# A change to a kernel

A Trainium2 kernel in raw Bass. Each change is traced through the code before it is run; then its result is given, and at the end why.

## The inputs

From the reference program:

~~~python
D_MODEL = 1024
BATCH = 1
SEQ = 128
DEPTH = 4
DEC_BATCH = 1
DEC_SEQ = 512
PAST_LEN = 128
GRID_W = 64
N_MIXERS = 3
N_ATTN_LAYERS = (DEPTH + 2) // 3
N_RWKV_LAYERS = (DEPTH + 1) // 3
N_POOL_LAYERS = DEPTH // 3
MLA_HEADS = 16
Q_LORA_RANK = 384
KV_LORA_RANK = 256
QK_NOPE_DIM = 64
QK_ROPE_DIM = 32
V_HEAD_DIM = 64
ROPE_THETA = 10000.0
Q_BLOCK = 128
RWKV_HEAD = 64
RWKV_HEADS = D_MODEL // RWKV_HEAD
DECAY_LORA = 64
AAA_LORA = 64
GATE_LORA = 128
RWKV_GN_EPS = 64e-5
POOL_WINDOWS = (2, 4, 8, 16)
POOL_GROUP = D_MODEL // len(POOL_WINDOWS)
D_FF = -(-8 * D_MODEL // (3 * 256)) * 256
ALPHA = (2 * DEPTH) ** 0.25
BETA = (8 * DEPTH) ** -0.25
LN_EPS = 1e-5
RMS_EPS = 1e-6
kernel_name = 'hybrid_mla_rwkv7_pool_diffusion_step'
~~~

The reference program's inputs, by name, type and shape:

~~~text
x_prompt: float32 [1, 128, 1024]
x_sample: float32 [1, 512, 1024]
cache_ckv: float32 [1, 2, 128, 256]
cache_kpe: float32 [1, 2, 128, 32]
state_wkv: float32 [1, 1, 2, 16, 64, 64]
c: float32 [1, 1024]
c_ctx: float32 [1024]
ada_w: float32 [4, 1024, 6144]
ada_b: float32 [4, 6144]
ln_g: float32 [4, 2, 1024]
ln_b: float32 [4, 2, 1024]
ffn_wg: float32 [4, 1024, 2816]
ffn_wu: float32 [4, 1024, 2816]
ffn_wd: float32 [4, 2816, 1024]
mla_wq_a: float32 [2, 1024, 384]
mla_q_norm: float32 [2, 384]
mla_wq_b: float32 [2, 384, 1536]
mla_wkv_a: float32 [2, 1024, 288]
mla_kv_norm: float32 [2, 256]
mla_wkv_b: float32 [2, 256, 2048]
mla_wo: float32 [2, 1024, 1024]
rwkv_mu: float32 [1, 6, 1024]
rwkv_wr: float32 [1, 1024, 1024]
rwkv_wk: float32 [1, 1024, 1024]
rwkv_wv: float32 [1, 1024, 1024]
rwkv_w0: float32 [1, 2, 1024]
rwkv_w1: float32 [1, 2, 1024, 64]
rwkv_w2: float32 [1, 2, 64, 1024]
rwkv_a0: float32 [1, 2, 1024]
rwkv_a1: float32 [1, 2, 1024, 64]
rwkv_a2: float32 [1, 2, 64, 1024]
rwkv_g1: float32 [1, 1024, 128]
rwkv_g2: float32 [1, 128, 1024]
rwkv_k_k: float32 [1, 1024]
rwkv_k_a: float32 [1, 1024]
rwkv_r_k: float32 [1, 16, 64]
rwkv_lnx_g: float32 [1, 1024]
rwkv_lnx_b: float32 [1, 1024]
rwkv_wo: float32 [1, 1024, 1024]
pool_w: float32 [1, 4, 256, 256]
pool_scale: float32 [1, 1024]
~~~

## The kernel

This version passes the check below. Parts that the changes do not touch are left out, as marked.

~~~python
from collections import namedtuple
from contextlib import ExitStack
import numpy as np
import concourse.bass as bass
from concourse import mybir
F32 = mybir.dt.float32
F32R = mybir.dt.float32r
U32 = mybir.dt.uint32
ALU = mybir.AluOpType
ACT = mybir.ActivationFunctionType
AX = mybir.AxisListType
P = 128
D = 1024
KD = D // P
TS, TP = 512, 128
T = TS + TP
HT = T // 2
DEPTH = 4
PAST = 128
GRID_W = 64
HEADS = 16
# ... lines 22 to 31 left out
NCH = TS // P + 1
KEYS = PAST + T
OUT_BUFFERS = 4
CH = 8
RAW, RS = 3, 4
MIXER = [i % 3 for i in range(DEPTH)]
ADA_SLOTS, ADA_SPLITS = 4, 3
ADA_UNITS = 24
# ... lines 40 to 48 stand in the diff
USED_BASE = [LATE_STEPS + _n for _n in UNIT_BASE]
RED_BASE = [ADA_LATE + _n // 2 for _n in UNIT_BASE]
_UP = {**{_f: (_f,) for _f in range(10)}, **{_f: (_f + 2,) for _f in range(12, 20)}}
# ... lines 52 to 60 left out
CK = 64
NC = T // CK
# ... lines 63 to 73 left out
C_MLA_IN, C_MLA_V, C_MLA_HEADS, C_OUT = 6, 2, HEADS // 2, KD
C_RWKV_LORA, C_RWKV_UP, C_RWKV_RKV = 3, 5, 24
C_POOL = 2
HEADS_AT = C_MLA_IN + C_MLA_V
HEADS_AHEAD = 2
BLOCKS = 10
C_FFN = (NF * 2 * KD + NF * KD) // CH
C_MIX = [C_MLA_IN + C_MLA_V + C_MLA_HEADS + C_OUT, C_RWKV_LORA + C_RWKV_UP + C_RWKV_RKV + C_OUT, C_POOL]
# ... lines 82 to 84 left out
NCHUNK = LAYER_BASE[-1]
# ... lines 86 to 93 left out
class Chain:
    def __init__(self, eng, sem):
        self.eng, self.sem, self.n, self.loop = eng, sem, 0, None
    def enter(self, i, per):
        self.loop, self.start = (i, per), self.n
    def leave(self, iters):
        i, per = self.loop
        assert self.n - self.start == per, (self.n - self.start, per)
        self.n, self.loop = self.start + per * iters, None
    def __call__(self, ins):
        self.n += 1
        ins.then_inc(self.sem, 1)
        self.eng.wait_ge(self.sem, self.n if self.loop is None else self.loop[0] * self.loop[1] + self.n)
# ... lines 107 to 119 left out
FILLS = (("z0", -2), ("z1", -2), ("A0", 2), ("A1", 2), ("A2", 2), ("bonus", 2), ("norm", 3), ("spread0", 3), ("spread1", 3),
         ("V", 1), ("W", 1), ("X", 1))
OPENING = {-1: (("A0", 2), ("A1", 2), ("A2", 2), ("V", 1), ("W", 1), ("X", 1)),
# ... lines 123 to 126 left out
MLA_IN = (3, 4, 5, 0, 1, 2)
# ... lines 128 to 133 left out
def rwkv_chunks():
# ... lines 135 to 161 left out
    for t0 in range(0, len(tiles), CH):
        runs = []
        for c, k in tiles[t0:t0 + CH]:
# ... lines 165 to 170 left out
class Weights:
# ... lines 172 to 176 left out
    def leave(self, iters):
        i, per = self.loop
        assert self.tile - self.start == per * CH
        self.tile, self.loop = self.start + per * iters * CH, None
    def next(self, n=1):
        c, k = divmod(self.tile, CH)
# ... lines 183 to 193 left out
def build(nc, a, o):
    ctx = ExitStack()
    with ctx:
        def sb(name, shape, dt=F32, st=None):
            return (st or ctx).enter_context(nc.sbuf_tensor(name, shape, dt))
        def sem(name):
            return ctx.enter_context(nc.semaphore(name))
# ... lines 201 to 203 left out
        raw = sb("w_raw", [P, RAW, CH * P])
# ... lines 205 to 209 left out
        sc_c = sb("silu_c", [P, KD, 2])
# ... lines 211 to 227 left out
        PIECES = ((0, 0, HT, 0), (1, 0, TS - HT, 0), (1, TS - HT, HT, 1))
        w_land = [sem(f"w_land{i}") for i in range(RAW)]
        w_split = sem("w_split")
        w_hi_done = sem("w_hi_done")
        w_used = sem("w_used")
        w_part = [sem(f"w_part{i}") for i in range(RAW)]
        chain_dve, chain_act, chain_pool = sem("chain_dve"), sem("chain_act"), sem("chain_pool")
        stage_end = sem("stage_end")
# ... lines 236 to 242 stand in the diff
            pass
        def scope(fill):
            m = M()
            with ExitStack() as st:
                fill(m, lambda n, s, dt=F32: sb(n, s, dt, st))
            return m
        def f_ada(m, g):
            m.rows = g("ada_rows", [4, 6 * D])
            m.hi, m.lo = ([g(f"ada_{n}{i}", [P, 4, 512], F32R) for i in range(ADA_SPLITS)] for n in ("hi", "lo"))
            m.ring = [g(f"ada_ring{i}", [P, 4, 512]) for i in range(ADA_SLOTS)]
        def f_late(m, g):
# ... lines 254 to 261 stand in the diff
                m.t32 = g(f"f_t32{L}", [P, 2, T])
                m.part, m.owed = m.t32[:, 0, 0:ADA_UNITS // 2 * 32], m.t32[:, 1, 0:OWED // 2 * 32]
                m.sil, m.a32 = g(f"f_sil{L}", [P, 2, T]), g(f"f_a32{L}", [P, 2, T])
                m.ahi, m.alo = g(f"f_ahi{L}", [P, FHALF[0], T], F32R), g(f"f_alo{L}", [P, FHALF[0], T], F32R)
                m.unit = [g(f"f_unit{L}{i}", [P, 4, 512]) for i in range(2)]
                m.acc = g(f"f_acc{L}", [P, 2, 512])
            return f
        def f_ln(t):
            def f(m, g):
                g(f"ln_gap{t}", [P, (KD if t % 2 else 2 * KD) * T])
                m.X, m.S = g(f"ln_X{t}", [P, 3, T]), g(f"ln_S{t}", [P, 5, T])
                m.diag = [m.X[:, n, :] for n in range(2)]
            return f
        def f_mla(L):
            def f(m, g):
# ... lines 277 to 280 left out
                m.khi, m.klo = g(f"m_khi{L}", [P, 2, KEYS], F32R), g(f"m_klo{L}", [P, 2, KEYS], F32R)
                m.K = g(f"m_K{L}", [P, 2, KEYS])
                m.V = g(f"m_V{L}", [P, 6, D])
                with ExitStack() as e:
                    h = lambda n, s, dt=F32: sb(n, s, dt, e)
                    m.q32 = h(f"m_q32{L}", [P, 3, T])
                    m.c32 = h(f"m_c32{L}", [P, 2, KEYS])
# ... lines 288 to 293 left out
                m.O = g(f"m_O{L}", [P, T])
                m.diag = g(f"m_diag{L}", [P, BLOCKS, P])
                m.neg = g(f"m_neg{L}", [P, 2])
# ... lines 297 to 303 stand in the diff
            m.hset = [(g(f"r_hhi{i}", [P, KD, T], F32R), g(f"r_hlo{i}", [P, KD, T], F32R)) for i in range(2)]
            m.t32 = g("r_t32", [P, 2, T])
            m.xx = g("r_xx", [P, KD, T])
            m.o32 = g("r_o32", [P, OUT_BUFFERS, T])
            m.act32 = g("r_act", [P, T])
        def f_rwb(m, g):
# ... lines 310 to 313 left out
            flat = lambda t: t.rearrange("p a t -> p (a t)").rearrange("p (c a t) -> p c a t", c=NC, a=2)
            m.AR, m.BT, m.KT = ([None] * 3 for _ in range(3))
            m.AR[0] = [flat(x[:, 2 * d:2 * d + 2, :]) for d in range(2)]
# ... lines 317 to 366 left out
            m.hp = g("p_hp", [P, 2, T + 64])
            m.b = g("p_b", [P, 2, T + 64])
            m.cnt = g("p_cnt", [P, 4, T])
# ... lines 370 to 376 stand in the diff
        m_rwa, m_rwc, m_pool = scope(f_rwa), scope(f_rwc), scope(f_pool)
        r_d = nc.dram_tensor("r_scratch", (KD, P, T), F32, kind="Internal").ap()
        k_d = nc.dram_tensor("k_scratch", (KD, P, T), F32, kind="Internal").ap()
        v_d = nc.dram_tensor("v_scratch", (NCH, P, D), F32, kind="Internal").ap()
# ... lines 381 to 386 left out
        def sems(tag, names):
            return namedtuple("Sems", names)(*[sem(f"{tag}_{n}") for n in names.split()])
# ... lines 389 to 395 left out
        q_ln = uses("ln", dict(ksum=1, d=2, sh=KD - 2, sq=KD, cp=2, red=4, acc=2, tr=4, rd=1, var=1, sd=1, diag=2, bc=2, cen=KD, nrm=KD), 2 * DEPTH)
        ln_fin = sem("ln_fin")
        q_ffn = uses("ffn", dict(xa=KD, mm=NF, sil=NF, act=NF, hi=NF, lo=NF, down=2 * KD, upd=2 * KD), DEPTH)
        q_out = uses("out", dict(mm=KD, upd=KD), DEPTH)
        q_mla = dict(zip(m_mla, uses("mla", dict(
            tab=112, in_mm=6, in_ev=5, kr=1, st=2, rot=1, sums=2, v_mm=12, v_ev=12, head_mm=24, q_ev=16, sc=80, nmax=80, pexp=80, tr=80,
            pta=80, ptd=72, av=40, oev=16, diag=80, ohi=16, olo=16, cd=3, rsd=2, hi2=2, kc=1, klo=1, rec=40), len(m_mla))))
        q_rwa = sems("rwa", "val hi lo mm ev hid hidlo st xs")
        s_rst = [sem(f"rwa_store{i}") for i in range(OUT_BUFFERS)]
        q_rwb = sems("rwb", "const ready ld ldr ldv ldg scan kys ex e0 ka kksq spr til prod filled emptied ast ald inv xst xld "
                            "sc msk tk bk r rev u uev ds S0 S1 first y yev tsum tmu cen tsq tvar rsd trc zt zst sst vb st zlo back")
        s_zld = sem("rwb_zload")
# ... lines 408 to 417 left out
        def _(sp):
# ... lines 419 to 424 left out
            def stream(first, last):
                n = first
                while n < last:
                    loops = (last - n) // RAW
                    if n >= RAW and n % RAW == 0 and loops > 1:
                        with sp.Fori(0, loops) as i:
                            for u in range(RAW):
                                chunk(u, n, a["w"][i * RAW + (n + u)], i * RAW + (n + u - RAW + 1))
                        n += loops * RAW
                    else:
                        chunk(n % RAW, n, a["w"][n], n - RAW + 1 if n >= RAW else None)
                        n += 1
            def pieces(first, order, n0=0, n1=None):
                for n, runs in enumerate(order[n0:n1], first + n0):
                    if n >= RAW:
                        sp.wait_ge(w_split, n - RAW + 1)
                    k = 0
                    for c, k0, count in runs:
                        sp.dma_start(raw[:, n % RAW, k * P:(k + count) * P], a["w"][first + c][:, k0 * P:(k0 + count) * P]
                                     ).then_inc(w_part[n % RAW] if k else w_land[n % RAW], 16)
                        k += count
            def heads(L):
# ... lines 447 to 463 left out
                def values(j):
# ... lines 465 to 470 left out
                    for h in range(2):
                        n0 = j * P + 64 * h
                        sp.dma_start(m.v[b][HALF[h], :, :], v_d.rearrange("c (f t) n -> t (c f) n", f=2)[:, :, n0:n0 + CK]).then_inc(q.ldv, 16)
                        sp.dma_start(m.S0[b][HALF[h], :, :], a["s0"][j][HALF[h], :, HALF[h]]).then_inc(q.ldv, 16)
# ... lines 475 to 498 left out
                def inverses_in(j):
# ... lines 500 to 502 left out
                    if j >= 1:
                        sp.wait_ge(q.emptied, FILL["X", j - 1])
# ... lines 505 to 514 left out
                pieces(first, order, len(order) - 2, len(order) - 1)
# ... lines 516 to 523 left out
                pieces(first, order, len(order) - 1)
                for i in spans():
# ... lines 526 to 550 left out
                    if i == -2:
                        receptances(1)
                        stream(first + len(order), first + len(order) + RAW)
# ... lines 554 to 556 left out
            src = a["ada_w"][0].rearrange("(k p) n -> p k n", p=P)
            for u in range(ADA_FIRST):
                slot = u % ADA_SLOTS
                if u >= ADA_SLOTS:
                    sp.wait_ge(ada_lo, u - ADA_SLOTS + 1)
                sp.dma_start(m_ada.ring[slot][:, :, :],
                             src[:, 4 * (u % 2):4 * (u % 2) + 4, (u // 2) * 512:(u // 2 + 1) * 512]
# ... lines 564 to 578 stand in the diff
                    pieces(LAYER_BASE[L], rwkv_chunks(), 0, -2)
# ... lines 580 to 593 stand in the diff
                    pieces(LAYER_BASE[L], [[(c, 0, CH)] for c in MLA_IN])
                    stream(LAYER_BASE[L] + C_MLA_IN, LAYER_BASE[L + 1])
                else:
                    stream(LAYER_BASE[L], LAYER_BASE[L + 1])
        @block.gpsimd
        def _(pool):
            def split(raw_slot, slot, land, used, n1):
# ... lines 601 to 604 left out
                pool.wait_ge(w_hi_done, n1)
                half = CH * P // 2
                nc.gpsimd.tensor_tensor(wlo[:, slot, 0:half], raw[:, raw_slot, 0:half], whi[:, slot, 0:half].bitcast(F32),
# ... lines 608 to 619 stand in the diff
                def keys(j):
                    if j:
                        pool.wait_ge(q.emptied, FILL["bonus", j - 1])
# ... lines 623 to 647 left out
                def product(j):
# ... lines 649 to 669 left out
                for i in spans():
                    if 0 <= i + 2 < PAIRS:
                        scaled(i + 2, 0)
                        scaled(i + 2, 1)
                        product(i + 2)
# ... lines 675 to 683 left out
                stream(heads_at, heads_at + 2)
                pool.wait_ge(q.y, 10 * PAIRS)
                pool.wait_ge(q.emptied, FILL["bonus", FINAL])
                v = m.v[FINAL % 3]
# ... lines 688 to 696 stand in the diff
                    pool.wait_ge(q.rec, q.at.rec + 5 * j + u // 2 + 1)
# ... lines 698 to 710 stand in the diff
            heads_at = LAYER_BASE[mixed] + C_RWKV_LORA + C_RWKV_UP + C_RWKV_RKV
            stream(0, HEADS_AT + HEADS_AHEAD)
            attention(0)
            stream(HEADS_AT + HEADS_AHEAD + HEADS // 2, LAYER_BASE[mixed])
            landed, order = [0] * RAW, rwkv_chunks()
            def rwkv_pieces(n0, n1):
                for n, runs in enumerate(order[n0:n1], LAYER_BASE[mixed] + n0):
# ... lines 718 to 727 left out
            stream(heads_at + 2, LAYER_BASE[pooled] + RS)
            pool.wait_ge(pooled_tiles.val, pooled_tiles.at.val + KD)
            stream(LAYER_BASE[pooled] + RS, LAYER_BASE[again] + HEADS_AT + HEADS_AHEAD)
            attention(again)
            stream(LAYER_BASE[again] + HEADS_AT + HEADS_AHEAD + HEADS // 2, NCHUNK)
        @block.tensor
        def _(pe):
# ... lines 735 to 752 left out
            def ada():
                m = m_ada
                def turned_rows(cb):
                    pe.wait_ge(ada_row, cb + 1)
                    for n in range(4 * cb, 4 * cb + 4):
                        mm(ps[:, 6, 2 * n:2 * n + 2], m.rows[0:4, n * P:(n + 1) * P], fold, start=True, stop=True)
                for cb in range(ADA_FIRST // 2):
                    if cb >= 2:
                        pe.wait_ge(ada_row, cb - 1)
                    for kh in range(2):
                        unit = 2 * cb + kh
                        pe.wait_ge(ada_lo, unit + 1)
                        hi, lo = m.hi[unit % ADA_SPLITS], m.lo[unit % ADA_SPLITS]
                        for n, r in enumerate((hi, lo)):
                            for k in range(4):
                                last = mm(ps[0:4, 4 + cb % 2, :], sc_hl[:, 4 * kh + k, :], r[:, k, :],
                                          start=kh == 0 and n == 0 and k == 0, stop=kh == 1 and n == 1 and k == 3)
                        last.then_inc(ada_mm, 1)
                    if cb >= 2:
                        turned_rows(cb - 2)
                turned_rows(ADA_FIRST // 2 - 2)
                turned_rows(ADA_FIRST // 2 - 1)
                end()
                end()
            def twins(KT, hi, lo, pairs, ready, highs):
                chunks = [W.next(CH) for _ in pairs]
# ... lines 779 to 799 left out
            def selected(sums, n, b=2):
                part = sums.rearrange("p (c d t r) -> p c t d r", c=n, d=2, r=4)
# ... lines 802 to 804 left out
            def unit_sums(L):
                pe.wait_ge(unit_red, RED_BASE[L] + UNITS_OF[L] // 2)
                selected(m_ffn[L].part, ADA_UNITS // 2).then_inc(unit_sum, 1)
# ... lines 808 to 818 left out
            def totals(t, upd, at):
                m, q = m_ln[t], q_ln[t]
                pe.wait_ge(q.sh, q.at.sh + KD - 2)
                pe.wait_ge(q.acc, q.at.acc + 1)
                turned(t, m.S[:, 0, :], 2)
                pe.wait_ge(q.acc, q.at.acc + 2)
# ... lines 825 to 843 left out
            def ffn(L):
                m, q = m_ffn[L], q_ffn[L]
                f0, dn = 0, 0
                for nf in FHALF:
# ... lines 848 to 862 left out
                    for c in range(KD):
                        if c == 1:
                            pe.wait_ge(q.act, q.at.act + f0)
                        if L == 0 and f0 < NF and c == 1:
                            pe.wait_ge(unit_red, ADA_LATE + OWED // 2)
                            selected(m.owed, OWED // 2, 6).then_inc(unit_sum, 1)
# ... lines 869 to 895 left out
            def mla(L):
                m, q = m_mla[L], q_mla[L]
                if L:
                    for last in twins(KD, lambda k: m.hhi[:, k, :], lambda k: m.hlo[:, k, :], (0, 1), splits(q_split[2 * L]), (q_split[2 * L].hi, q_split[2 * L].at.hi)):
                        last.then_inc(q.in_mm, 1)
                for p in range(2 if L else 0, 4):
                    panel(KD, lambda k: m.hhi[:, k, :], lambda k: m.hlo[:, k, :], p,
                          None if p else splits(q_split[2 * L])).then_inc(q.in_mm, 1)
# ... lines 904 to 914 left out
                for p in range(4, 6):
                    b = 2 * p - 7
                    pe.wait_ge(q.in_ev, q.at.in_ev + p - 2)
                    panel(KD, lambda k: m.hhi[:, k, :], lambda k: m.hlo[:, k, :], b).then_inc(q.in_mm, 1)
# ... lines 919 to 1034 left out
                if L == 0:
                    pe.wait_ge(unit_red, ADA_LATE)
                    selected(m.part[:, :], ADA_LATE, 4).then_inc(unit_sum, 1)
# ... lines 1038 to 1041 left out
            def rwkv(L):
# ... lines 1043 to 1104 left out
                def scores(j, s):
# ... lines 1106 to 1111 left out
                    for d in range(2):
                        c = at(d, s)
                        t0, o0 = c * CK, 3 * CK * d
# ... lines 1115 to 1121 left out
                def turn_keys(j, s):
                    g, b = 10 * j + s, j % 3
                    wait(q.bk, g)
                    for d in range(2):
                        t0 = at(d, s) * CK
# ... lines 1127 to 1167 left out
                def solve(j, s):
                    g = 10 * j + s
                    if s == 0:
                        pe.wait_ge(q.emptied, FILL["X", j])
# ... lines 1172 to 1223 left out
                def corner(j, name):
                    X, A = m.XF[j % 2], m.stage[j % 2]
# ... lines 1226 to 1395 left out
        def _(act):
# ... lines 1397 to 1399 left out
            def ada():
                m = m_ada
                for u in range(ADA_FIRST + 3):
                    if u < ADA_FIRST:
                        act.wait_ge(ada_land[u % ADA_SLOTS], 16 * (u // ADA_SLOTS + 1))
                        if u >= ADA_SPLITS:
                            act.wait_ge(ada_mm, u - ADA_SPLITS + 1)
                        nc.scalar.copy(m.hi[u % ADA_SPLITS][:, :, :], m.ring[u % ADA_SLOTS][:, :, :]).then_inc(ada_hi, 1)
                    if u >= 4 and u % 2 == 0:
                        cb = u // 2 - 2
                        act.wait_ge(ada_mm, 2 * cb + 2)
                        nc.scalar.copy(m.rows[0:4, cb * 512:(cb + 1) * 512], ps[0:4, 4 + cb % 2, :]).then_inc(ada_row, 1)
# ... lines 1412 to 1414 left out
            def load_unit(L, h):
                if h >= 2:
                    act.wait_ge(unit_used, USED_BASE[L] + h - 1)
# ... lines 1418 to 1436 left out
            def squares(t, upd, at):
                m, q = m_ln[t], q_ln[t]
                af(warm, eps[:, 3:4], ACT.Sqrt, bias=eps[:, 3:4])
                for c in range(KD):
# ... lines 1441 to 1444 left out
                    if c in (4, 5):
                        nc.scalar.copy(m.X[:, c - 3, :], x[:, c, :]).then_inc(q.cp, 1)
# ... lines 1447 to 1482 left out
            def mla(L):
                m, q = m_mla[L], q_mla[L]
                jj = L // 3
                if L:
                    split_h(2 * L, x, lambda kt, cd: (hmix[:, 0, kt, cd:cd + 1], hmix[:, 1, kt, cd:cd + 1]), m.t32, m.hhi,
                            q_ln[2 * L - 1])
                else:
                    split_h(2 * L, x, lambda kt, cd: (mods[0][:, KD + kt, cd:cd + 1], mods[0][:, kt, cd:cd + 1]), m.t32, m.hhi)
# ... lines 1491 to 1495 left out
                for kt in range(2):
                    act.wait_ge(q.in_mm, q.at.in_mm + kt + 1)
                    nc.scalar.copy(halves(m.c32[:, kt, PAST:KEYS]), pair(kt)).then_inc(q.in_ev, 1)
                    act.wait_ge(q.in_ev, q.at.in_ev + kt + 1)
                    last = af(m.sq[:, kt, :], m.c32[:, kt, PAST:KEYS], ACT.Square)
                last.then_inc(q.st, 1)
                act.wait_ge(q.in_mm, q.at.in_mm + 4)
# ... lines 1503 to 1510 left out
                act.wait_ge(q.cd, q.at.cd + 2)
                nc.scalar.copy(m.khi[:, :, :], m.c32[:, :, :]).then_inc(q.hi2, 1)
                act.dma_start(o["ckv"][jj], m.c32[:, :, PAST + TS:KEYS]).then_inc(outs_done, 16)
                act.dma_start(o["kpe"][jj], m.kraw[0:32, TS:T]).then_inc(outs_done, 16)
                af(m.sq[:, 0, :], m.q32[:, 0, :], ACT.Square)
                for kt in range(1, 3):
                    act.wait_ge(q.in_mm, q.at.in_mm + kt + 4)
# ... lines 1518 to 1530 left out
                act.wait_ge(q.cd, q.at.cd + 3)
# ... lines 1532 to 1536 left out
                def expanded(j):
                    act.wait_ge(q.head_mm, q.at.head_mm + 3 * j + 1)
                    nc.scalar.copy(m.K[64:128, 1, :].rearrange("p (h t) -> p h t", h=2), ps[64:128, 0:2, 0:KEYS // 2]).then_inc(q.pta, 1)
# ... lines 1540 to 1552 left out
                    nc.scalar.copy(dst, ps[:, 5 if u < 8 else 4, 0:P]).then_inc(q.pta, 1)
                def hi_part(j, n):
                    t0, t1 = ((0, TS), (TS, T))[n]
                    act.wait_ge(q.oev, q.at.oev + 2 * j + n + 1)
# ... lines 1557 to 1564 stand in the diff
                    if j:
                        hi_part(j - 1, 1)
                    exponential(j, 1)
# ... lines 1568 to 1573 left out
            def rwkv(L):
# ... lines 1575 to 1579 left out
                for kt in range(KD):
# ... lines 1581 to 1587 left out
                    for cd, (t0, t1) in enumerate(((0, TS), (TS, T))):
                        last = af(x[:, kt, t0:t1], x[:, kt, t0:t1], ACT.Identity,
                                  bias=hmix[:, 1, kt, cd:cd + 1], scale=hmix[:, 0, kt, cd:cd + 1])
# ... lines 1591 to 1926 left out
            nc.scalar.copy(sc_hi[:, :, :], sc_c[:, :, :]).then_inc(s_init, 1)
# ... lines 1928 to 1938 left out
        def _(dve):
            end = Ends(dve)
            ch = Chain(dve, chain_dve)
            tt, ts, stt, cp = nc.vector.tensor_tensor, nc.vector.tensor_scalar, nc.vector.scalar_tensor_tensor, nc.vector.tensor_copy
            def ada():
                m = m_ada
                for u in range(ADA_FIRST):
                    dve.wait_ge(ada_hi, u + 1)
                    tt(m.lo[u % ADA_SPLITS][:, :, :], m.ring[u % ADA_SLOTS][:, :, :], m.hi[u % ADA_SPLITS][:, :, :].bitcast(F32),
                       ALU.subtract).then_inc(ada_lo, 1)
# ... lines 1949 to 1975 left out
            def unit_step(L, h):
# ... lines 1977 to 1980 left out
                acc, unit = m.acc, m.unit[h % 2]
                for k in range(4):
                    for cd in range(2):
                        by = sc_c[:, 4 * kh + k, cd:cd + 1]
# ... lines 1985 to 1990 left out
                last.then_inc(unit_used, 1)
                dve.wait_ge(unit_used, USED_BASE[L] + h + 1)
                if kh:
                    flat = acc.rearrange("p d n -> p (d n)")
                    out = m.owed[:, 32 * c:32 * c + 32] if h < owed else m.part[:, 32 * c - 16 * owed:32 * c - 16 * owed + 32]
                    nc.vector.tensor_reduce(out, flat.rearrange("p (b x) -> p b x", x=32), AX.X, ALU.add, apply_transpose=True).then_inc(unit_red, 1)
                    dve.wait_ge(unit_red, RED_BASE[L] + c + 1)
# ... lines 1998 to 2018 left out
            def sums(t, c, upd, at):
# ... lines 2020 to 2026 left out
                elif c == 3:
                    dve.wait_ge(q.d, q.at.d + 2)
                    dve.wait_ge(upd, at + 4)
                    add(m.X[:, 0, :], x[:, 0:4, :]).then_inc(q.red, 1)
# ... lines 2031 to 2033 left out
                elif c == 5:
                    dve.wait_ge(q.red, q.at.red + 2)
                    dve.wait_ge(q.cp, q.at.cp + 2)
                    add(m.S[:, 0, :], m.X[:, :, :]).then_inc(q.red, 1)
                    dve.wait_ge(q.sq, q.at.sq + 6)
                    add(m.S[:, 1, :], m.S[:, 2:5, :]).then_inc(q.red, 1)
                elif c == 6:
                    dve.wait_ge(q.red, q.at.red + 4)
                    dve.wait_ge(upd, at + 7)
                    tt(m.S[:, 0, :], m.S[:, 0, :], x[:, 6, :], ALU.add).then_inc(q.acc, 1)
                    dve.wait_ge(q.sq, q.at.sq + 7)
                    tt(m.S[:, 1, :], m.S[:, 1, :], m.S[:, 2, :], ALU.add).then_inc(q.acc, 1)
            def scales(t):
# ... lines 2047 to 2064 left out
                stt(cols[:, 5, :], cols[:, 4, :], 1.0 / D, cols[:, 2, :], ALU.mult, ALU.add).then_inc(q.var, 1)
# ... lines 2066 to 2069 left out
            def normalise(t, step, ahead=2):
# ... lines 2071 to 2078 left out
                for k in range(KD):
# ... lines 2080 to 2083 left out
                    step(k)
            def norm_and_split(t, t32, hhi, hlo, affine=True):
# ... lines 2086 to 2097 left out
                for kt in range(KD):
                    last = ts(x[:, kt, :], x[:, kt, :], lna[:, t % 2, 0, kt:kt + 1], lna[:, t % 2, 1, kt:kt + 1], ALU.mult, ALU.add)
                ch(last)
            def ffn(L):
# ... lines 2102 to 2106 left out
                for nf in FHALF:
# ... lines 2108 to 2119 left out
                    if L == 0 and f0 < NF:
                        dve.wait_ge(unit_sum, 2)
                        ch(cp(mods[0][:, 40:48, :], ps[:, 6, HT:HT + 16].rearrange("p (t c) -> p t c", c=2)))
                        shifted(0, 40, 48)
                    for c in range(KD):
# ... lines 2125 to 2127 left out
                        if ahead and f0 == NF and c == 4:
                            dve.wait_ge(unit_sum, L + 3)
# ... lines 2130 to 2152 left out
            def mla(L):
                m, q = m_mla[L], q_mla[L]
                jj = L // 3
                qn = C("qn").rearrange("p (l k) -> p l k", l=2)[:, jj, :]
                kvn = C("kvn").rearrange("p (l k) -> p l k", l=2)[:, jj, :]
                if L:
# ... lines 2159 to 2167 stand in the diff
                    c = m.c32[:, kt, PAST:KEYS]
# ... lines 2169 to 2174 stand in the diff
                for kt in range(3):
                    c = m.q32[:, kt, :]
                    last = stt(c, c, qn[:, kt:kt + 1], m.rs[:, 0, :], ALU.mult, ALU.mult)
                last.then_inc(q.cd, 1)
# ... lines 2179 to 2181 left out
                def expanded(j):
                    dve.wait_ge(q.head_mm, q.at.head_mm + 3 * j + 1)
                    cp(m.K[0:64, 0, :].rearrange("p (h t) -> p h t", h=2), ps[0:64, 0:2, 0:KEYS // 2])
# ... lines 2185 to 2187 left out
                def output(j, n):
                    t0, t1 = ((0, TS), (TS, T))[n]
# ... lines 2190 to 2192 left out
                    ch(cp(m.O[:, t0:t1], ps[:, 7, 0:t1 - t0]))
                    tt(m.O[:, t0:t1], ps[:, 6, 0:t1 - t0], m.O[:, t0:t1], ALU.mult).then_inc(q.oev, 1)
                def maximum(j, u):
                    g, b = BLOCKS * j + u, 2 * (u % 2)
                    dve.wait_ge(q.sc, q.at.sc + g + 1)
                    s, over = (ps[:, b:b + 2, 0:HT], AX.XY) if u < 8 else (ps[:, b, 0:P], AX.X)
                    ch(nc.vector.tensor_reduce(m.mx[:, u % 2:u % 2 + 1], s, over, ALU.max))
                    ts(m.neg[:, u % 2:u % 2 + 1], m.mx[:, u % 2:u % 2 + 1], -SM_SCALE, None, ALU.mult).then_inc(q.nmax, 1)
                def turned(j, u):
                    g = 5 * j + u // 2
                    dve.wait_ge(q.tr, q.at.tr + BLOCKS * j + u + 1)
                    if g >= 2:
# ... lines 2205 to 2227 stand in the diff
                for j in range(HEADS // 2):
                    expanded(j)
                    queries(j, 0)
# ... lines 2231 to 2235 left out
                        output(j - 1, 1)
                    maximum(j, 1)
                    for u in range(8):
                        turned(j, u)
# ... lines 2240 to 2250 stand in the diff
                output(HEADS // 2 - 1, 1)
                if L == 0:
                    dve.wait_ge(unit_sum, 1)
                    ch(cp(mods[0][:, 16:40, :], ps[:, 4, HT:HT + 8 * ADA_LATE].rearrange("p (t c) -> p t c", c=2)))
                    modulation(0, 16, 40)
                out_proj(L, mods[L % 2][:, 2 * KD:3 * KD, :])
            def rwkv(L):
                m, q = m_rwa, q_rwa
                def neighbours(kt):
# ... lines 2260 to 2262 left out
                    cp(xx[:, TS - 1:TS + 1], h[:, TS - 2:TS + 2:3])
                    for t0, t1 in ((0, TS), (TS, T)):
                        last = tt(xx[:, t0 + 1:t1 - 1], h[:, t0:t1 - 2], h[:, t0 + 2:t1], ALU.add)
                    ch(last)
                    ch(stt(xx, xx, 0.5, h, ALU.mult, ALU.subtract))
                ORDER = (0, 1, 4, 5, 2, 3)
                def lo_part(n):
                    idx, kt = divmod(n, KD)
                    dve.wait_ge(q.hi, n + 1)
                    hi, lo = m.hset[HSET[idx]]
                    tt(lo[:, kt, :], m.t32[:, kt % 2, :], hi[:, kt, :].bitcast(F32), ALU.subtract).then_inc(q.lo, 1)
# ... lines 2274 to 2277 left out
                def body(idx, kt):
# ... lines 2279 to 2281 left out
                    if idx >= 2 and kt == 0:
                        lo_part(n - 1)
# ... lines 2284 to 2286 left out
                    stt(m.t32[:, kt % 2, :], m.xx[:, kt, :], mu_c[:, ORDER[idx], kt:kt + 1], x[:, kt, :],
                        ALU.mult, ALU.add).then_inc(q.val, 1)
                    if n >= 1 and not (idx >= 2 and kt == 0):
                        lo_part(n - 1)
# ... lines 2291 to 2300 left out
                lo_part(6 * KD - 1)
                m, q = m_rwb, q_rwb
                SS = (q.S0, q.S1)
                flat = lambda t: t.rearrange("p c t -> p (c t)")
                dve.wait_ge(q_rwa.mm, DOWNS)
                ts(m.cols[:, :], rwp[:, :, 5], -1.0, 1.0, ALU.mult, ALU.add).then_inc(q.ready, 1)
# ... lines 2307 to 2325 left out
                def scan(j):
# ... lines 2327 to 2329 left out
                    for d in range(2):
                        nc.vector.tensor_tensor_scan(flat(m.PS[:, d, :, :]), flat(m.keep[:, :, :]), flat(m.LW[:, d, :, :]), 0.0, ALU.mult, ALU.add).then_inc(q.scan, 1)
# ... lines 2332 to 2350 left out
                def mean(j):
                    dve.wait_ge(q.tsum, j + 1)
                    ch(nc.vector.tensor_reduce(m.mu[:, :], m.ys[:, :, :], AX.X, ALU.add))
                    ts(m.mu[:, :], m.mu[:, :], 1.0 / 64, None, ALU.mult).then_inc(q.tmu, 1)
                def variance(j):
                    dve.wait_ge(q.tsq, j + 1)
                    nc.vector.tensor_reduce(m.var[:, :], m.y2[:, :, :], AX.X, ALU.add).then_inc(q.tvar, 1)
# ... lines 2358 to 2369 left out
                def lo_part(kt):
                    dve.wait_ge(q.st, kt + 1)
                    tt(m_rwc.hlo[:, kt, :], m_rwc.z32[:, kt, :], m_rwc.hhi[:, kt, :].bitcast(F32), ALU.subtract).then_inc(q.zlo, 1)
                def final_norm(j):
# ... lines 2374 to 2383 left out
                    nc.vector.tensor_reduce(m.var[:, :], y2, AX.X, ALU.add).then_inc(q.tvar, 1)
# ... lines 2385 to 2516 left out
            def pooling(L):
# ... lines 2518 to 2520 left out
                def lo_part(kt):
                    dve.wait_ge(qq.hi, qq.at.hi + kt + 1)
                    tt(m.hlo[:, kt, :], m.t32[:, kt % 2, :], m.hhi[:, kt, :].bitcast(F32), ALU.subtract).then_inc(qq.lo, 1)
# ... lines 2524 to 2646 left out
    for L in range(DEPTH):
# ... lines 2648 to 2704 left out
def kernel(**inputs):
# ... lines 2706 to 2711 left out
    stream = np.empty((NCHUNK, P, CH, P), np.float32)
# ... lines 2713 to 2717 left out
    parts = dict(
# ... lines 2719 to 2726 left out
    s0 = w["state_wkv"][0, 0].reshape(2, KD, 2, 64, 64)
# ... lines 2728 to 2730 left out
    arrays = dict(
# ... lines 2732 to 2734 left out
        s0=s0b,
# ... lines 2736 to 2754 left out
~~~

## The check

Each version is built for the chip and then run in the instruction-level simulator with its race detector on. The run must end, and the outputs must be finite and agree with the reference within bounds. A version can fail by a data race, a semaphore race, a deadlock, NaN or inf, wrong values, a read of memory that it has not written, or a refusal by the build. The simulator fills memory that was never written with NaN and refuses most reads of bytes that still belong to an earlier tile. The race detector takes semaphore waits and drains, with what follows from them, as order. Queue order serves between TensorE's matmuls and transposes, except in the row-tile case below; on another engine it does not order a compute instruction's write after an earlier compute instruction's read, whatever the distance. It also counts as data races, when nothing orders them, two engines on one PSUM bank and 32-partition quadrant, reads included; two matmuls from different row tiles of one tiling mode into one bank and quadrant; and two Pool instructions in which different Q7 cores both read or both write the same 16 partitions, the cores being counted from each operand's start partition. A wait on an engine's compute instruction covers its earlier compute instructions. Most reads of SBUF or PSUM bytes last written under another tensor's name are refused, padding included.

## Change 1, to the kernel above

~~~diff
--- before.py
+++ after.py
@@ -40,9 +40,12 @@
 UNIT = 4 * 512
 ADA_FIRST = 8
 ADA_LATE = 6
-LATE_STEPS = KD * ADA_LATE
-LATE_BUFFERS = 3
+EARLY = 2
+LATE_STEPS = KD * EARLY
+PAIR_STEPS = KD * (ADA_LATE - EARLY)
 LATE_PAIR = 7
+PER_PAIR = 5
+LATE_TOTAL = {(1, 7): 2, (3, 1): 3, (4, 7): 4, (6, 3): 5}
 OWED = 4
 UNITS_OF = [ADA_UNITS + OWED] + [ADA_UNITS] * (DEPTH - 2)
 UNIT_BASE = [sum(UNITS_OF[:_l]) for _l in range(DEPTH - 1)]
@@ -236,7 +239,7 @@
         s_init, s_const, s_x = sem("s_init"), sem("s_const"), sem("s_x")
         ada_land = [sem(f"ada_land{i}") for i in range(ADA_SLOTS)]
         unit_land = [sem(f"unit_land{i}") for i in range(2)]
-        unit_used, unit_red, unit_sum = sem("unit_used"), sem("unit_red"), sem("unit_sum")
+        unit_used, unit_red, unit_sum, late_used = sem("unit_used"), sem("unit_red"), sem("unit_sum"), sem("late_used")
         ada_mm, ada_row, ada_hi, ada_lo = sem("ada_mm"), sem("ada_row"), sem("ada_hi"), sem("ada_lo")
         outs_done = sem("outs_done")
         class M:
@@ -254,8 +257,13 @@
             g("late_gap0", [P, 6 * T])
             m.acc = [g("late_acc0", [P, 2, 512])]
             g("late_gap1", [P, 2 * T - 1024 + 6 * T])
-            m.step = [g(f"late_step{i}", [P, 512]) for i in range(LATE_BUFFERS)]
+            m.step = [g(f"late_step{n}", [P, 512]) for n in range(2)]
+            m.product = g("late_product", [P, 512])
             m.acc.append(g("late_acc1", [P, 2, 512]))
+        def f_early(m, g):
+            g("early_gap", [P, 20 * T + 3 * T + P + 6 * T + 6 * KEYS + 3 * D - 2 * T])
+            m.step = [g(f"early_step{n}", [P, 512]) for n in range(4)]
+            m.acc = g("early_acc", [P, 2, 512])
         def f_ffn(L):
             def f(m, g):
                 m.hhi, m.hlo = g(f"f_hhi{L}", [P, KD, T], F32R), g(f"f_hlo{L}", [P, KD, T], F32R)
@@ -297,7 +305,9 @@
                 m.total = g(f"m_total{L}", [P, BLOCKS])
                 m.rc = g(f"m_rc{L}", [P, BLOCKS])
                 m.mx = g(f"m_mx{L}", [P, 2])
-                m.part = g(f"m_part{L}", [P, 32 * ADA_LATE]) if L == 0 else None
+                if L == 0:
+                    g("m_tail", [P, 208])
+                    m.part = g("m_part", [P, 32 * ADA_LATE])
             return f
         def f_rwa(m, g):
             m.hid = {k: (g(f"r_{k}hi", [P, T], F32R), g(f"r_{k}lo", [P, T], F32R)) for k in "wag"}
@@ -370,7 +380,7 @@
         m_rwb = scope(f_rwb)
         whi = sb("w_hi", [P, RS, CH * P], F32R)
         wlo = sb("w_lo", [P, RS, CH * P], F32R)
-        m_ada, m_late = scope(f_ada), scope(f_late)
+        m_ada, m_early, m_late = scope(f_ada), scope(f_early), scope(f_late)
         m_ffn = [scope(f_ffn(L)) for L in range(DEPTH)]
         m_ln = [scope(f_ln(t)) for t in range(2 * DEPTH)]
         m_mla = {L: scope(f_mla(L)) for L in range(DEPTH) if MIXER[L] == 0}
@@ -564,15 +574,24 @@
                              ).then_inc(ada_land[slot], 16)
             pieces(0, [[(c, 0, CH)] for c in MLA_IN], 0, 1)
             sp.dma_start(x[:, :, :], a["x"].rearrange("k p t -> p k t")).then_inc(s_x, 16)
+            def early_step(s):
+                c, k = divmod(s, KD)
+                if s == 0:
+                    sp.wait_ge(ada_lo, ADA_FIRST)
+                if s >= 4:
+                    sp.wait_ge(unit_used, s - 3)
+                cb = c + ADA_FIRST // 2
+                sp.dma_start(m_early.step[s % 4][:, :], a["ada_w"][0][k * P:(k + 1) * P, cb * 512:(cb + 1) * 512]
+                             ).then_inc(ada_land[s % 4], 16)
             def late_step(s):
                 c, k = divmod(s, KD)
                 if s == 0:
                     sp.wait_ge(q_mla[0].in_mm, q_mla[0].at.in_mm + C_MLA_IN)
-                if s >= LATE_BUFFERS:
-                    sp.wait_ge(unit_used, s - LATE_BUFFERS + 1)
-                cb = c + ADA_FIRST // 2
-                sp.dma_start(m_late.step[s % LATE_BUFFERS][:, :], a["ada_w"][0][k * P:(k + 1) * P, cb * 512:(cb + 1) * 512]
-                             ).then_inc(ada_land[s % LATE_BUFFERS], 16)
+                if s >= 2:
+                    sp.wait_ge(late_used, s - 1)
+                cb = c + EARLY + ADA_FIRST // 2
+                sp.dma_start(m_late.step[s % 2][:, :], a["ada_w"][0][k * P:(k + 1) * P, cb * 512:(cb + 1) * 512]
+                             ).then_inc(ada_land[s % 2], 16)
             for L in range(DEPTH):
                 if MIXER[L] == 1:
                     held = LAYER_BASE[L] + C_RWKV_LORA + C_RWKV_UP + C_RWKV_RKV + RAW
@@ -580,14 +599,21 @@
                     heads(L)
                     stream(held, LAYER_BASE[L + 1])
                 elif L == 0:
-                    pieces(0, [[(c, 0, CH)] for c in MLA_IN], 1)
+                    pieces(0, [[(c, 0, CH)] for c in MLA_IN], 1, 3)
+                    for s in range(4):
+                        early_step(s)
+                    pieces(0, [[(c, 0, CH)] for c in MLA_IN], 3)
                     n = HEADS_AT + HEADS_AHEAD + RAW
-                    stream(C_MLA_IN, n)
-                    for s in range(LATE_BUFFERS):
+                    stream(C_MLA_IN, HEADS_AT + 1)
+                    for i, (s0, s1) in enumerate(((4, 7), (7, 11), (11, 13), (13, LATE_STEPS))):
+                        for s in range(s0, s1):
+                            early_step(s)
+                        stream(HEADS_AT + 1 + i, HEADS_AT + 2 + i)
+                    for s in range(2):
                         late_step(s)
                     for j in range(LATE_PAIR):
                         stream(n + j, n + j + 1)
-                        for s in range(LATE_PAIR * j + LATE_BUFFERS, min(LATE_PAIR * (j + 1) + LATE_BUFFERS, LATE_STEPS)):
+                        for s in range(PER_PAIR * j + 2, min(PER_PAIR * (j + 1) + 2, PAIR_STEPS)):
                             late_step(s)
                     stream(n + LATE_PAIR, LAYER_BASE[1])
                 elif MIXER[L] == 0:
@@ -608,12 +634,13 @@
                                         ALU.subtract)
                 nc.gpsimd.tensor_tensor(wlo[:, slot, half:], raw[:, raw_slot, half:], whi[:, slot, half:].bitcast(F32),
                                         ALU.subtract).then_inc(w_split, 1)
+            late_chain = Chain(pool, chain_pool)
             def stream(first, last):
                 for n in range(first, last):
                     split(n % RAW, n % RS, 16 * (n // RAW + 1), n - RS + 1 if n >= RS else None, n + 1)
             def heads():
                 m, q = m_rwb, q_rwb
-                ch = Chain(pool, chain_pool)
+                ch = late_chain
                 tt = nc.gpsimd.tensor_tensor
                 c3 = lambda t: t.rearrange("p (c t) -> p c t", c=NC)
                 CC = [P, NC, CK]
@@ -688,9 +715,11 @@
                 tt(v[:, :, :], v[:, :, :], m.bon[FINAL % 4][:, :].unsqueeze(2).to_broadcast(CC), ALU.mult).then_inc(q.vb, 1)
             def attention(L):
                 m, q = m_mla[L], q_mla[L]
+                ch = late_chain
                 chunk = LAYER_BASE[L] + HEADS_AT + HEADS_AHEAD
-                def lo_part(j):
-                    for n, (t0, t1) in enumerate(((0, TS), (TS, T))):
+                def lo_part(j, parts=(0, 1)):
+                    for n in parts:
+                        t0, t1 = ((0, TS), (TS, T))[n]
                         pool.wait_ge(q.ohi, q.at.ohi + 2 * j + n + 1)
                         nc.gpsimd.tensor_tensor(m.hlo[:, j, t0:t1], m.O[:, t0:t1], m.hhi[:, j, t0:t1].bitcast(F32), ALU.subtract).then_inc(q.olo, 1)
                 def diagonal(j, u):
@@ -698,13 +727,39 @@
                     if j:
                         pool.wait_ge(q.av, q.at.av + 5 * j - (1 if u < 8 else 0))
                     nc.gpsimd.tensor_tensor(m.diag[:, u, :], ident, m.rc[:, u:u + 1].to_broadcast([P, P]), ALU.mult).then_inc(q.diag, 1)
+                def late_step(s):
+                    c, k = divmod(s, KD)
+                    pool.wait_ge(ada_land[s % 2], 16 * (ADA_FIRST // ADA_SLOTS + LATE_STEPS // 4 + s // 2 + 1))
+                    if k == 0 and c >= 2:
+                        pool.wait_ge(unit_red, EARLY + c - 1)
+                    if s == 0:
+                        pool.wait_ge(q.in_mm, q.at.in_mm + C_MLA_IN)
+                    step, acc, product = m_late.step[s % 2], m_late.acc[c % 2], m_late.product
+                    for cd in range(2):
+                        by = sc_c[:, k, cd:cd + 1]
+                        if k == 0:
+                            last = nc.gpsimd.tensor_scalar(acc[:, cd, :], step[:, :], by, None, ALU.mult)
+                        else:
+                            ch(nc.gpsimd.tensor_scalar(product[:, :], step[:, :], by, None, ALU.mult))
+                            last = nc.gpsimd.tensor_tensor(acc[:, cd, :], acc[:, cd, :], product[:, :], ALU.add)
+                            if cd == 0:
+                                ch(last)
+                    last.then_inc(late_used, 1)
+                    pool.wait_ge(late_used, s + 1)
+                def late_steps(j, n0, n1):
+                    if L == 0 and j < LATE_PAIR:
+                        for s in range(PER_PAIR * j + n0, min(PER_PAIR * j + n1, PAIR_STEPS)):
+                            late_step(s)
                 for j in range(HEADS // 2):
-                    if L == 0 and j == LATE_PAIR:
-                        pool.wait_ge(unit_used, LATE_STEPS)
+                    late_steps(j, 0, 2)
                     if j:
-                        lo_part(j - 1)
+                        lo_part(j - 1, (0,))
                     stream(chunk + j, chunk + j + 1)
+                    if j:
+                        lo_part(j - 1, (1,))
                     for u in range(BLOCKS):
+                        if u in (0, 2, 4):
+                            late_steps(j, 2 + u // 2, 3 + u // 2)
                         diagonal(j, u)
                 lo_part(HEADS // 2 - 1)
             mixed = MIXER.index(1)
@@ -1557,8 +1612,8 @@
                     nc.scalar.copy(m.hhi[:, j, t0:t1], m.O[:, t0:t1]).then_inc(q.ohi, 1)
                 for j in range(HEADS // 2):
                     expanded(j)
-                    if L == 0 and j == 7:
-                        act.wait_ge(unit_red, ADA_LATE - 1)
+                    if L == 0 and j == LATE_PAIR:
+                        act.wait_ge(unit_red, ADA_LATE)
                     if j:
                         hi_part(j - 1, 0)
                     exponential(j, 0)
@@ -2159,9 +2214,32 @@
                     norm_and_split(2 * L - 1, m.t32, m.hhi, m.hlo)
                 else:
                     split_lo(2 * L, m.t32, m.hhi, m.hlo)
+                def late_total(c):
+                    if c >= EARLY:
+                        dve.wait_ge(late_used, KD * (c - EARLY + 1))
+                    acc = m_late.acc[c % 2] if c >= EARLY else m_early.acc
+                    flat = acc.rearrange("p d n -> p (d n)").rearrange("p (b x) -> p b x", x=32)
+                    nc.vector.tensor_reduce(m.part[:, 32 * c:32 * c + 32], flat, AX.X, ALU.add, apply_transpose=True).then_inc(unit_red, 1)
+                def early_steps(s0, s1):
+                    for s in range(s0, s1) if L == 0 else ():
+                        c, k = divmod(s, KD)
+                        dve.wait_ge(ada_land[s % 4], 16 * (ADA_FIRST // ADA_SLOTS + s // 4 + 1))
+                        for cd in range(2):
+                            by, acc = sc_c[:, k, cd:cd + 1], m_early.acc[:, cd, :]
+                            if k:
+                                last = stt(acc, m_early.step[s % 4][:, :], by, acc, ALU.mult, ALU.add)
+                            else:
+                                last = ts(acc, m_early.step[s % 4][:, :], by, None, ALU.mult)
+                        last.then_inc(unit_used, 1)
+                        dve.wait_ge(unit_used, s + 1)
+                        if k == KD - 1:
+                            late_total(c)
+                            dve.wait_ge(unit_red, c + 1)
+                early_steps(0, 8)
                 dve.wait_ge(q.tab, q.at.tab + 16 * 7)
                 dve.wait_ge(q.in_mm, q.at.in_mm + 3)
                 tt(halves(m.kraw[:, :]), pair(2), halves(m.tab[:, 2, :]), ALU.mult).then_inc(q.kr, 1)
+                early_steps(8, 11)
                 dve.wait_ge(q.rsd, q.at.rsd + 1)
                 ch(nc.vector.reciprocal(m.rs[:, 1, :], m.rs[:, 1, :]))
                 for kt in range(2):
@@ -2169,6 +2247,7 @@
                     stt(c, c, kvn[:, kt:kt + 1], m.rs[:, 1, :], ALU.mult, ALU.mult).then_inc(q.cd, 1)
                 dve.wait_ge(q.hi2, q.at.hi2 + 1)
                 tt(m.klo[:, :, :], m.c32[:, :, :], m.khi[:, :, :].bitcast(F32), ALU.subtract).then_inc(q.klo, 1)
+                early_steps(11, LATE_STEPS)
                 dve.wait_ge(q.rsd, q.at.rsd + 2)
                 dve.wait_ge(q.in_ev, q.at.in_ev + 5)
                 ch(nc.vector.reciprocal(m.rs[:, 0, :], m.rs[:, 0, :]))
@@ -2205,23 +2284,6 @@
                         dve.wait_ge(q.av, q.at.av + g - 1)
                     b, n = (4, 512) if u < 8 else (5, P)
                     cp(m.pt[:, g % 2, u % 2, 0:n], ps[:, b, 0:n]).then_inc(q.ptd, 1)
-                def late_step(s):
-                    c, k = divmod(s, KD)
-                    dve.wait_ge(ada_land[s % LATE_BUFFERS], 16 * (ADA_FIRST // ADA_SLOTS + s // LATE_BUFFERS + 1))
-                    if k == 0 and c >= 2:
-                        dve.wait_ge(unit_red, c - 1)
-                    step, acc = m_late.step[s % LATE_BUFFERS], m_late.acc[c % 2]
-                    for cd in range(2):
-                        by = sc_c[:, k, cd:cd + 1]
-                        if k:
-                            last = nc.vector.scalar_tensor_tensor(acc[:, cd, :], step[:, :], by, acc[:, cd, :], ALU.mult, ALU.add)
-                        else:
-                            last = nc.vector.tensor_scalar(acc[:, cd, :], step[:, :], by, None, ALU.mult)
-                    last.then_inc(unit_used, 1)
-                    dve.wait_ge(unit_used, s + 1)
-                def late_total(c):
-                    flat = m_late.acc[c % 2].rearrange("p d n -> p (d n)").rearrange("p (b x) -> p b x", x=32)
-                    nc.vector.tensor_reduce(m.part[:, 32 * c:32 * c + 32], flat, AX.X, ALU.add, apply_transpose=True).then_inc(unit_red, 1)
                 def reciprocals(j, qt):
                     dve.wait_ge(q.pexp, q.at.pexp + BLOCKS * j + 2 * qt + 2)
                     nc.vector.reciprocal(m.rc[:, 2 * qt:2 * qt + 2], m.total[:, 2 * qt:2 * qt + 2]).then_inc(q.rec, 1)
@@ -2240,11 +2302,8 @@
                         maximum(j, u + 2)
                         if u % 2:
                             reciprocals(j, u // 2)
-                        s = LATE_PAIR * j + u
-                        if L == 0 and u < LATE_PAIR and s < LATE_STEPS:
-                            late_step(s)
-                            if s % KD == KD - 1:
-                                late_total(s // KD)
+                        if L == 0 and (j, u) in LATE_TOTAL:
+                            late_total(LATE_TOTAL[j, u])
                     turned(j, 9)
                     reciprocals(j, 4)
                 output(HEADS // 2 - 1, 0)
~~~

### Trace

1. The diff, hunk by hunk.
- Constants: EARLY=2, LATE_STEPS=8·2=16, PAIR_STEPS=8·4=32, PER_PAIR=5, LATE_TOTAL names four (j,u) places. USED_BASE shifts with LATE_STEPS.
- New semaphore `late_used`.
- `f_late`: two step buffers plus `late_product`. New `f_early`: four steps and one acc behind a gap.
- `f_mla`: `m_tail` [P,208] before `m_part`.
- SP: `early_step` and `late_step`, both incrementing `ada_land`; the stream is cut at chunks 9 to 12.
- Pool: one shared `late_chain`; `late_step` moves here from DVE; `lo_part` is split around `stream`.
- ACT: at pair 7 the wait becomes unit_red ≥ 6.
- DVE: early steps among the input norms; late totals at four places.

2. Late layout, in fp32 elements from the scope base. gap0 3840, acc0 3840..4864, gap1 4096, step0 8960..9472, step1 ..9984, product ..10496, acc1 ..11520. `late_product` takes the bytes of the former third step, so nothing else moves. Does Pool write there while the inputs are still read? Its first step has `pool.wait_ge(q.in_mm, q.at.in_mm + C_MLA_IN)`, after all six input products. The product buffer is first written at s=1, later. That closes it.

3. Early layout. The gap is 27·640+128+6·768+3·1024 = 25088; steps 25088..27136, acc ..28160. The ada ring ends at 6144+6·2048+4·2048 = 26624, so the first three early steps land on ring[3]. `sp.wait_ge(ada_lo, ADA_FIRST)` follows all DVE reads of the ring, and DVE waited `ada_hi`, so ACT's reads are covered too. The 3072 elements equal half of `m_V`, apparently tiles 3 to 5. The V evacuation and the first lines of `f_mla` are left out, so that overlap, and `m_part` against the scratch, cannot be settled.

4. DVE early step. For s=0, ada_land[0] must reach 16·(2+0+1)=48, the ring having given 32. s=7: slot 3, 16·(2+1+1)=64. s=15: slot 3, 96. The accumulate at k reads what k-1 wrote; `dve.wait_ge(unit_used, s + 1)` stands between them. c=1 restarts the acc after `dve.wait_ge(unit_red, c + 1)`. unit_used ends at 16, equal to LATE_STEPS in USED_BASE. These close.

5. Pool late step. s=0 waits 16·(2+4+0+1)=112; s=31 on slot 1 waits 16·(6+15+1)=352. For k>0: `ch(...)` after the product, an add, `ch(last)` for cd=0, the second product, its add, then late_used and a wait. The product is never rewritten before its read has completed. For k=0 two writes go to different acc halves, both starting at partition 0, so each Q7 core keeps its own partitions. fp32 SBUF operands with a [P,1] pointer touch no PSUM. It is sound.

6. Pool against DVE totals. Step 7 is j=1, u=0; total 2 at (1,7) waits late_used 8. Step 15 is first in j=3; total 3 at (3,1) waits 16. Step 23 is j=4, u=2; total 4 at (4,7) waits 24. Step 31 opens j=6 as its second; total 5 at (6,3) waits 32. Pool step 16 waits unit_red ≥ 3 (total 2) and step 24 waits ≥ 4 (total 3), both made earlier. Step 23 needs only diagonals 0 and 1 of its pair. No cycle appears.

7. SP against Pool in the pairs. Iteration j issues steps 5j+2..5j+6 after chunk 13+j, which waits for Pool's split of chunk 10+j in pair j. Pool's steps 5j and 5j+1, before that split, came from iteration j-1. The last, 5j+6, waits late_used 5j+5, given at u=4 of pair j. Closed.

8. Pair 7. ACT's `act.wait_ge(unit_red, ADA_LATE)` orders its write of hhi[6] and hhi[7] after every total. Pool writes hlo[6] over step0 and step1 only after its own step 31, and after `ohi`. Moving part 1 of `lo_part` behind `stream` removes no wait. It closes.

9. Now `ada_land` where early hands over to late. Early 12 uses slot 0 and raises ada_land[0] from 80 to 96; early 13 does the same on slot 1. Late 0 raises ada_land[0] from 96 to 112, late 1 ada_land[1]. Is early 12 known complete when late 0 is issued? SP's last unit_used wait is in early 15: `sp.wait_ge(unit_used, s - 3)` = 12, covering steps 0 to 11 only. Late 0 has no late_used wait, because `if s >= 2` skips it. Its sole own wait is in_mm ≥ 6.

10. Does in_mm ≥ 6 carry DVE's steps 12 and 13? The sixth panel waits in_ev ≥ 3. ACT's first two are the c32 copies, and the third appears to be the q32[0] copy, since ACT squares `m.q32[:, 0, :]` after `q.cd + 2`, before it takes panels 5 and 6. DVE gives cd 1 and 2 before `early_steps(11, LATE_STEPS)`. So in_mm 6 does not depend on early 12.

11. The remaining SP wait is chunk 12's, w_split ≥ 10, meaning chunk 9 is split, which needs the hi copy of chunk 9. That copy's place is left out. Early 13 to 15 stand after chunk 11, which needs chunk 8's hi copy (w_split ≥ 9). DVE gives cd 3 only after those steps, so chunk 8's copy must not depend on cd 3, or the kernel stops. If chunk 9's copy depended on cd 3, chunk 12 would order late 0 behind early 13. Its slot is free at w_used 6, which also comes before cd 3, so nothing printed gives that order.

12. Consequence. With early 12 and late 0 both in flight on ada_land[0], DVE's wait for 96 may be met by increments of either. The Trainium skill's DMA page says that two DMAs in flight sharing one semaphore can let a wait pass before the first has landed, and asks for one per in-flight slot. Early slot s to s+4 is guarded by unit_used and late s to s+2 by late_used; only the handover has no guard.

13. Weighing. Arithmetic, layouts and totals agree. The handover on ada_land[0] and ada_land[1] is the one unguarded reuse on the printed lines. A stop from hi-copy placement and a V overlap rest on unseen lines and rank below. The forecast is a semaphore race at the DVE wait for early step 12, with a pass left open by the unseen place of chunk 9's hi copy.

Verdict before the run: it fails with a semaphore race (chance of passing: 36 in 100).

### Result

The version failed with a semaphore race.

~~~text
SemaphoreRace: SP (I-119) increments semaphore 116:ada_land0 from 96 to 112 and is not ordered after DVE (I-35295)'s wait for it >= 96, which can be met by SP (I-107) (incremented it to 96) and also by this update: on hardware the wait may pass after either.
~~~

## Trying a fix

Steps 9 and 12 found it: I-107 is early 12 (80 to 96), I-119 is late 0 (96 to 112), and DVE's wait for 96 lies between. Late 1 repeats the slip on `ada_land[1]`. A repair must hold late 0 and 1 for `unit_used` 13 and 14.

~~~diff
--- before.py
+++ after.py
@@ -590,4 +590,6 @@
                 if s >= 2:
                     sp.wait_ge(late_used, s - 1)
+                else:
+                    sp.wait_ge(unit_used, LATE_STEPS - 3 + s)
                 cb = c + EARLY + ADA_FIRST // 2
                 sp.dma_start(m_late.step[s % 2][:, :], a["ada_w"][0][k * P:(k + 1) * P, cb * 512:(cb + 1) * 512]
~~~

Late 0 now follows DVE's step 12 and late 1 its step 13, so neither increment can meet an early wait. Early 12 to 15 are issued before either, and DVE's path to them should need no chunk from 13 on, since those reuse slots freed by head products. No count or buffer moves. What remains is a race the first report hid, perhaps between the early buffers and the V tiles, on left-out lines. Chance of passing: 82 in 100.

The patched version passed the check.

The run confirms that the two waits remove the reported race and that the path to `unit_used` 13 and 14 does not stop; the patched version was not run on a chip. It cures the fault. The order it adds is that SP issues late 0 and what follows it only after DVE's early step 12, and late 1 and what follows it only after early step 13. "A repair must hold" is too strong: separate landing semaphores for the late steps, if two are free, would also serve, and so would ordering each late increment after the increments that the early wait counted. The forecast on chunks from 13 on leaned on left-out lines.

## Why change 1 failed

The deciding rule behind the message is this: on a semaphore that only DMAs raise, an increment that a `>=` wait did not count has to be ordered after that wait or after the increments it counted. The Trainium skill's DMA page agrees: a later DMA's engine completions can fill an earlier one's count. Before the change the earlier users were the ring units, likely ordered by ACT's `ada()` ahead of its input split. A chip could multiply a partly landed early step 12; not run.

The trace in hindsight. The forecast was right. Step 9 decided it: SP's `unit_used` cover stops at step 11, and late step 0 has no `late_used` wait. Step 10 ruled out `in_mm` as the missing order, and step 12 named the pair.

Recounted and holding: 25088 for the early gap, 26624 for the ring's end, waits of 112 and 352, and the four total places.

Steps 3, 8, 10 and 11 leaned on left-out lines. The result settles step 11: chunk 9's hi copy did not order late step 0 behind DVE's wait for early step 12. The patched version keeps the code behind the stop weighed in step 13 and the possible overlap in step 3, and its run neither stopped nor reported a race there.

To carry over. When a DMA stream split into two phases keeps the same landing semaphores, check that the increment of the second phase's first transfer on each one is ordered after the consumer's last wait of the first phase, or after the increments which that wait counts; a guard of the form `if s >= 2` skips the first transfers, so their order has to come from elsewhere.
